# A change to a kernel

A Trainium2 kernel in raw Bass for eight cores. Each change is traced through the code before it is run; then its result is given, and at the end why.

## The inputs

From the reference program:

~~~python
D_MODEL = 1024
BATCH = 8
SEQ = 2048
DEPTH = 4
N_MIXERS = 3
N_A_LAYERS = (DEPTH + 2) // 3
N_B_LAYERS = (DEPTH + 1) // 3
N_C_LAYERS = DEPTH // 3
A_CHUNK = 128
A_GROUPS = 8
A_WIDTH = 3 * D_MODEL
A_GROUP_DIM = A_WIDTH // A_GROUPS
B_WIDTH = D_MODEL
B_WINDOWS = (2, 4, 8, 16)
B_GROUPS = len(B_WINDOWS)
B_GROUP_DIM = B_WIDTH // B_GROUPS
C_WIDTH = D_MODEL
C_KERNEL = 31
MLP_HIDDEN = 4 * D_MODEL
EPS = 1e-6
kernel_name = "interleaved_gmlp_pool_conformer_trunk"
def setup_inputs(seed: int = 0) -> dict:
    key = jax.random.key(seed)
    ks = iter(jax.random.split(key, 32))
    def nrm(shape, scale):
        return jax.random.normal(next(ks), shape, jnp.float32) * scale
    def gain(shape, noise=0.05):
        return 1.0 + nrm(shape, noise)
    na, nb, nc = N_A_LAYERS, N_B_LAYERS, N_C_LAYERS
    return {
        "x": nrm((BATCH, SEQ, D_MODEL), 1.0),
        "norm_mix": gain((DEPTH, D_MODEL)),
        "norm_mlp": gain((DEPTH, D_MODEL)),
        "norm_final": gain((D_MODEL,)),
        "a_w_in": nrm((na, D_MODEL, 2 * A_WIDTH), D_MODEL ** -0.5),
        "a_b_in": nrm((na, 2 * A_WIDTH), 0.01),
        "a_vn_g": gain((na, A_WIDTH)),
        "a_vn_b": nrm((na, A_WIDTH), 0.01),
        "a_w_s": nrm((na, A_GROUPS, A_CHUNK, A_CHUNK), A_CHUNK ** -0.5),
        "a_b_s": gain((na, A_GROUPS, A_CHUNK), 0.1),
        "a_w_out": nrm((na, A_WIDTH, D_MODEL), A_WIDTH ** -0.5),
        "b_w_in": nrm((nb, D_MODEL, B_WIDTH), D_MODEL ** -0.5),
        "b_w_grp": nrm((nb, B_GROUPS, B_GROUP_DIM, B_GROUP_DIM), B_GROUP_DIM ** -0.5),
        "b_b_grp": nrm((nb, B_GROUPS, B_GROUP_DIM), 0.01),
        "b_scale": gain((nb, B_WIDTH), 0.1),
        "b_w_out": nrm((nb, B_WIDTH, D_MODEL), B_WIDTH ** -0.5),
        "c_w_in": nrm((nc, D_MODEL, 2 * C_WIDTH), D_MODEL ** -0.5),
        "c_w_dw": nrm((nc, C_KERNEL, C_WIDTH), C_KERNEL ** -0.5),
        "c_b_dw": nrm((nc, C_WIDTH), 0.01),
        "c_ln_g": gain((nc, C_WIDTH)),
        "c_ln_b": nrm((nc, C_WIDTH), 0.01),
        "c_w_out": nrm((nc, C_WIDTH, D_MODEL), C_WIDTH ** -0.5),
        "m_w1": nrm((DEPTH, D_MODEL, MLP_HIDDEN), D_MODEL ** -0.5),
        "m_w2": nrm((DEPTH, MLP_HIDDEN, D_MODEL), MLP_HIDDEN ** -0.5),
    }
~~~

## The kernel

This version passes the check below. Parts that the changes do not touch are left out, as marked.

~~~python
import numpy as np
from contextlib import ExitStack
import concourse.bass as bass
import concourse.mybir as mybir
from concourse.bass_utils import run_bass_kernel_spmd
F32 = mybir.dt.float32
BF16 = mybir.dt.bfloat16
AF = mybir.ActivationFunctionType
ALU = mybir.AluOpType
D = 1024
KC = 8
AW = 3072
# ... lines 13 to 80 left out
def build_blocks(inp):
    f = {n: np.asarray(inp[n], dtype=np.float32) for n in DENSE}
    out = {n: rows(f[n]) for n in ("a_w_in", "b_w_in", "b_w_out", "c_w_in", "c_w_out", "m_w1")}
    out["m_w2"] = f["m_w2"].reshape(4, 8, 4, 128, D).transpose(0, 1, 3, 2, 4).reshape(4, 8, 128, 4096)
# ... lines 85 to 107 left out
class Engine:
# ... lines 109 to 112 left out
    def wait_ge(self, key):
        if key is None or self.marks.silent:
            return
        sem, n = self.marks.at[key]
        if self.seen.get(sem, 0) < n:
            self.seen[sem] = n
            self.e.wait_ge(self.marks.sems[sem], n)
class Ring:
# ... lines 121 to 127 left out
    def take(self, use, among=None):
        slot = next(s for s in self.order if among is None or s in among)
        self.order.remove(slot)
        self.order.append(slot)
        old, self.held[slot] = self.held[slot], use
# ... lines 133 to 143 stand in the diff
    dram = {}
    def din(name, shape):
        dram[name] = nc.dram_tensor(name, list(shape), F32, kind="ExternalInput").ap()
# ... lines 147 to 159 left out
    din("m_w1", (4, 8, 128, 4096))
    din("m_w2", (4, 8, 128, 4096))
    out_d = nc.dram_tensor("out", [D, S], F32, kind="ExternalOutput").ap()
    def sb(name, shape, dt, stack=es):
        return stack.enter_context(nc.sbuf_tensor(name, list(shape), dt))
    sem_names = ["x_in%d" % i for i in range(10)] + ["pv_in", "consts", "invc", "banks", "stat_mm", "squares", "presum", "log", "inv_root",
                 "inv", "h", "mh", "relu", "hidden", "x_sum", "brow", "v_bias", "masked", "wmb", "gain_bias", "gelu_v", "v_stat",
                 "aggr", "v_root", "v_inv", "v_norm", "gelu_u", "gate", "gated", "bsp", "halo", "p", "sums", "pooled", "grp",
                 "sig", "glu", "yT", "clear", "spread", "spread_p", "toep0", "toep1", "conv", "conv2", "acc", "mean", "var", "cinv", "cent", "z", "scaled"]
# ... lines 169 to 174 left out
    xT = sb("xT", (128, KC, S), F32)
    pv = sb("pv", (128, NPCOL), F32)
    ident = sb("ident", (128, 128), F32)
    onesf = sb("onesf", (128, 128), F32)
    cmask = sb("cmask", (128, 128), F32)
    invc = sb("invc", (128, 16), F32)
    onesm = sb("onesm", (128, 128), BF16)
    epst = sb("epst", (128, 1), F32)
    ring = [sb(f"ring{i}", (128, SLOT_ELEMS), BF16) for i in range(NSLOT)]
    sqb = [sb(f"rsq{i}", (128, 512), BF16) for i in range(NSQ)]
    sqsum = sb("sqsum", (128, 512), F32)
    sdb = [sb(f"rsd{i}", (128, 512), F32) for i in range(2)]
    hTp = [sb(f"hTp{i}", (128, KC, 512), BF16) for i in range(2)]
# ... lines 188 to 197 stand in the diff
        a_v = sb("a_v", (128, 4, AW), BF16, ph)
        a_wmb = sb("a_wmb", (128, 8, 128), BF16, ph)
        a_brow = sb("a_brow", (128, AW), BF16, ph)
        a_uT = sb("a_uT", (128, ACJ, 512), BF16, ph)
        a_gt = [sb(f"a_gt{i}", (128, 512), F32, ph) for i in range(2)]
        a_stats = sb("a_stats", (128, 4, 6, 6), F32, ph)
        a_mv = sb("a_mv", (128, 4, 2), F32, ph)
        a_sdv = sb("a_sdv", (128, 4), F32, ph)
        a_nmr = sb("a_nmr", (128, 4), F32, ph)
    uTf = a_uT[:].rearrange("p a b -> p (a b)")
    def f32_view(lo):
        return uTf[:, lo * 512:(lo + 4) * 512].bitcast(F32).rearrange("p (g t) -> p g t", g=8)
    a_wst, a_wmf, a_bsb = f32_view(0), f32_view(4), f32_view(8)
    a_bvr = uTf[0:1, 12 * 512:18 * 512]
    with ExitStack() as ph:
        b_pext = [sb(f"b_pext{i}", (128, KC, 528), F32, ph) for i in range(2)]
        b_tA = sb("b_tA", (128, KC, 528), F32, ph)
        b_tB = sb("b_tB", (128, 6, 528), F32, ph)
        b_pooled = sb("b_pooled", (128, KC, 512), BF16, ph)
        b_bsp = sb("b_bsp", (128, 8), F32, ph)
        b_fx = sb("b_fx", (128, 2, 16), F32, ph)
    with ExitStack() as ph:
        c_reg = sb("c_reg", (128, 32768), BF16, ph)
        c_y = sb("c_y", (128, 2, 512), BF16, ph)
        c_sg = [sb(f"c_sg{i}", (128, 512), F32, ph) for i in range(2)]
        c_rs1 = sb("c_rs1", (128, 512), F32, ph)
# ... lines 224 to 230 left out
    c_cT = [h[:].rearrange("p a b -> p (a b)").bitcast(F32) for h in hTp]
# ... lines 232 to 235 left out
    def slot(r, use):
        return r.of.get(use, 0) if mark.silent else r.of[use]
    def bank(use):
        return banks[slot(bank_ring, use)]
    def w_slot(use, a):
        s = ring[slot(w_ring, use)]
        return s[:].rearrange("p (a b) -> p a b", a=a)
    def c_acc(dc, tt):
        return c_low[:, tt, dc, :] if tt < 2 else c_up[:, dc, tt - 2, :]
    def mlp_free(l):
        return {0: ("s", l, 3, 23), 1: ("pooled", 3, 0), 2: ("cent", 1, 7)}[l % 3]
# ... lines 247 to 253 stand in the diff
            pe.wait_ge(("drained", old))
        return banks[i]
    def pe_stat(pe, k):
        bk = pe_take(pe, ("stat", k))
        for kc in range(KC):
            pe.wait_ge(("sq", k, kc))
            keys = [("sq_taken", k, kc)] + ([("stat", k)] if kc == 7 else [])
            pe.e.matmul(bk[:], lhsT=onesm[:], rhs=sqb[slot(sq_ring, (k, kc))][:], start=(kc == 0), stop=(kc == 7)).then_inc(*up("stat_mm", *keys))
    def pe_stat_sum(pe, k):
# ... lines 263 to 304 stand in the diff
    def pe_mixer_a(pe, l):
        def bias_rows():
            for vp in range(6):
                bk = pe_take(pe, ("bv", l, vp))
                pe.wait_ge(("bvr", l))
                pe.e.matmul(bk[:], lhsT=onesm[0:1, :], rhs=a_bvr[:, vp * 512:(vp + 1) * 512], start=True, stop=True).then_inc(*up("banks", ("bv", l, vp)))
        def v_part(tt):
            for vp in range(6):
                if tt == 0 and vp == 3:
                    for half in range(2):
                        bk = pe_take(pe, ("tr", l, half))
                        pe.wait_ge(("consts",))
                        pe.wait_ge(("wst", l))
                        for j in range(4):
                            tr = pe.e.transpose(out=bk[:, j * 128:(j + 1) * 128], in_=a_wst[:, half * 4 + j, :], identity=ident[:])
                        tr.then_inc(*up("banks", ("tr", l, half)))
                if tt == 0 and vp == 5:
                    for half in range(2):
                        bk = pe_take(pe, ("rs", l, half))
                        pe.wait_ge(("wmf", l, 1))
                        pe.e.matmul(bk[:], lhsT=onesf[:], rhs=a_wmf[:, half * 4:half * 4 + 4, :], start=True, stop=True).then_inc(
                            *up("banks", ("rs", l, half)))
                for c in range(4):
                    bk = pe_take(pe, ("v", l, tt, vp, c))
                    pe.wait_ge(("w", "wv", l, tt, vp))
                    pe.wait_ge(("h", l, tt, 7))
                    w = w_slot(("wv", l, tt, vp), 8)
                    for kc in range(KC):
                        mm = pe.e.matmul(bk[:], lhsT=hTp[tt % 2][:, kc, c * 128:(c + 1) * 128], rhs=w[:, kc, :], start=(kc == 0), stop=(kc == 7))
                    keys = [("v", l, tt, vp, c)] + ([("w_used", ("wv", l, tt, vp))] if c == 3 else [])
                    mm.then_inc(*up("banks", *keys))
        def u_group(tt, cj):
            bk = pe_take(pe, ("u", l, tt, cj))
            pe.wait_ge(("w", "wu", l, tt, cj // 4))
            pe.wait_ge(("h", l, tt, 7))
            w = w_slot(("wu", l, tt, cj // 4), 8)
            for kc in range(KC):
                mm = pe.e.matmul(bk[:], lhsT=w[:, kc, cj % 4 * 128:(cj % 4 + 1) * 128], rhs=hTp[tt % 2][:, kc, :], start=(kc == 0), stop=(kc == 7))
            keys = [("u", l, tt, cj)] + ([("w_used", ("wu", l, tt, cj // 4))] if cj % 4 == 3 else [])
            mm.then_inc(*up("banks", *keys))
        def s_group(tt, cj):
            bk = pe_take(pe, ("s", l, tt, cj))
            pe.wait_ge(("wmb", l))
            pe.wait_ge(("vn", l, tt, 3))
            for c in range(4):
                mm = pe.e.matmul(bk[:, c * 128:(c + 1) * 128], lhsT=a_v[:, c, cj * 128:(cj + 1) * 128], rhs=a_wmb[:, cj // 3, :], start=True, stop=True)
            mm.then_inc(*up("banks", ("s", l, tt, cj)))
        def o_part(tt):
            for dc in range(KC):
                bk = pe_take(pe, ("o", l, tt, dc))
                pe.wait_ge(("w", "wo", l, tt, dc // 2, 0))
                pe.wait_ge(("w", "wo", l, tt, dc // 2, 1))
                ws = [w_slot(("wo", l, tt, dc // 2, h), 16) for h in range(2)]
                for cj in range(ACJ):
                    pe.wait_ge(("gu", l, tt, cj))
                    mm = pe.e.matmul(bk[:], lhsT=ws[cj // 12][:, cj % 12, dc % 2 * 128:(dc % 2 + 1) * 128], rhs=a_uT[:, cj, :],
                                     start=(cj == 0), stop=(cj == 23))
                keys = [("o", l, tt, dc)] + ([("w_used", ("wo", l, tt, dc // 2, h)) for h in range(2)] if dc % 2 else [])
                mm.then_inc(*up("banks", *keys))
                if dc == 4 and tt + 2 < NT and (l == 0 or tt):
                    pe_stat_sum(pe, ("n", l, tt + 2))
                if tt == 3 and dc in (4, 7):
                    pe_stat_sum(pe, ("m", l, dc // 7))
# ... lines 368 to 371 left out
        if l == 3:
            pe_stat_sum(pe, ("n", l, 2))
        for tt in range(NT):
            lag = 2 if tt else 8
            for cj in range(ACJ):
                u_group(tt, cj)
                if l == 0 and tt == 0 and cj == 19:
                    pe_stat_sum(pe, ("n", l, 1))
# ... lines 380 to 386 left out
    def pe_mixer_b(pe, l):
        def p_part(tt):
            for dc in range(KC):
                bk = pe_take(pe, ("p", tt, dc))
                pe.wait_ge(("w", "bi", tt, dc // 4))
                pe.wait_ge(("h", l, tt, 7))
                w = w_slot(("bi", tt, dc // 4), 8)
                for kc in range(KC):
                    mm = pe.e.matmul(bk[:], lhsT=w[:, kc, dc % 4 * 128:(dc % 4 + 1) * 128], rhs=hTp[tt % 2][:, kc, :], start=(kc == 0), stop=(kc == 7))
                keys = [("p", tt, dc)] + ([("w_used", ("bi", tt, dc // 4))] if dc % 4 == 3 else [])
                mm.then_inc(*up("banks", *keys))
                if (tt, dc) == (0, 4):
                    pe_stat_sum(pe, ("n", l, 2))
                if (tt, dc) == (1, 7):
                    pe_stat_sum(pe, ("n", l, 3))
        def g_part(tt):
            wg = w_slot(("bg", tt), 16)
            for g in (3, 2, 1, 0):
                for ec in range(2):
                    bk = pe_take(pe, ("g", tt, g, ec))
                    pe.wait_ge(("w", "bg", tt))
                    pe.wait_ge(("pooled", tt, g))
                    for kk in range(2):
                        mm = pe.e.matmul(bk[:], lhsT=wg[:, g * 2 + kk, ec * 128:(ec + 1) * 128], rhs=b_pooled[:, 2 * g + kk, :], start=(kk == 0), stop=(kk == 1))
                    keys = [("g", tt, g, ec)] + ([("w_used", ("bg", tt))] if (g, ec) == (0, 1) else [])
                    mm.then_inc(*up("banks", *keys))
        def o_part(tt, h):
            for dc in range(4 * h, 4 * h + 4):
                bk = pe_take(pe, ("bo", tt, dc))
                pe.wait_ge(("w", "bo", tt, h))
                pe.wait_ge(("y2", tt, 0))
                w = w_slot(("bo", tt, h), 8)
                for kc in range(KC):
                    mm = pe.e.matmul(bk[:], lhsT=w[:, kc, dc % 4 * 128:(dc % 4 + 1) * 128], rhs=hTp[tt % 2][:, kc, :], start=(kc == 0), stop=(kc == 7))
                keys = [("bo", tt, dc)] + ([("w_used", ("bo", tt, h))] if dc % 4 == 3 else [])
                mm.then_inc(*up("banks", *keys))
# ... lines 423 to 427 left out
        for tt in range(NT):
# ... lines 429 to 431 left out
            if tt == 2:
                pe_stat_sum(pe, ("m", l, 0))
            o_part(tt, 1)
        pe_stat_sum(pe, ("m", l, 1))
    LOW, HIGH = (0, 1, 2, 3), (4, 5, 6, 7)
    def pe_mixer_c(pe, l):
        def glu(tt):
            for dc in range(KC):
                if tt < 2 and dc == 6:
                    pe_stat_sum(pe, ("n", l, tt + 2))
                for n in ("ca", "cg"):
                    bk = pe_take(pe, (n, tt, dc))
                    pe.wait_ge(("w", n, dc // 4))
                    pe.wait_ge(("h", l, tt, 7))
                    w = w_slot((n, dc // 4), 8)
                    for kc in range(KC):
                        mm = pe.e.matmul(bk[:], lhsT=w[:, kc, dc % 4 * 128:(dc % 4 + 1) * 128], rhs=hTp[tt % 2][:, kc, :], start=(kc == 0), stop=(kc == 7))
                    mm.then_inc(*up("banks", (n, tt, dc)))
        def conv(dc):
# ... lines 451 to 454 left out
            for j in range(4):
                bk = pe_take(pe, ("cv", dc, j), LOW)
                for c in range(8):
                    w0, w1 = (w_slot((n, dc % 2), 32)[:, j * 8 + c, :] for n in ("ca", "cg"))
                    pe.e.matmul(bk[:, c * 64:(c + 1) * 64], lhsT=w0, rhs=y[:, :, j * 8 + c], start=True, stop=False)
                    mm = pe.e.matmul(bk[:, c * 64 + 1:(c + 1) * 64], lhsT=w1, rhs=y[:, 0:63, j * 8 + c], start=False, stop=True)
                keys = [("w_used", (n, dc % 2)) for n in ("ca", "cg")] if j == 3 and dc > 5 else []
                mm.then_inc(*up("banks", ("cv", dc, j), *keys))
        def stat(bm, bq, tt, dc):
            for bk, n in ((bm, "cm"), (bq, "cq")):
                pe.wait_ge(("sq", (n, tt), dc))
                keys = [("sq_taken", (n, tt), dc)] + ([(n, tt)] if dc == 7 else [])
                pe.e.matmul(bk[:], lhsT=onesm[:], rhs=sqb[slot(sq_ring, ((n, tt), dc))][:], start=(dc == 0), stop=(dc == 7)).then_inc(
                    *up("stat_mm", *keys))
        def back01(tt):
            bm, bq = pe_take(pe, ("cm", tt + 2)), pe_take(pe, ("cq", tt + 2))
            bks = [pe_take(pe, ("co", tt, dc)) for dc in range(6)]
            for kc in range(KC):
                stat(bm, bq, tt + 2, kc)
                pe.wait_ge(("z", tt, kc))
                for dc in range(6):
                    pe.wait_ge(("w", "co", dc // 4))
                    w = w_slot(("co", dc // 4), 8)
                    mm = pe.e.matmul(bks[dc][:], lhsT=w[:, kc, dc % 4 * 128:(dc % 4 + 1) * 128], rhs=hTp[tt][:, kc, :], start=(kc == 0), stop=(kc == 7))
                    if kc == 7:
                        mm.then_inc(*up("banks", ("co", tt, dc)))
            back(tt, 6)
        def back(tt, first=0):
            for dc in range(first, KC):
                bk = pe_take(pe, ("co", tt, dc))
                pe.wait_ge(("z", tt, 7))
                w = w_slot(("co", dc // 4), 8)
                for kc in range(KC):
                    mm = pe.e.matmul(bk[:], lhsT=w[:, kc, dc % 4 * 128:(dc % 4 + 1) * 128], rhs=hTp[tt % 2][:, kc, :], start=(kc == 0), stop=(kc == 7))
                keys = [("co", tt, dc)] + ([("w_used", ("co", dc // 4))] if tt == 3 and dc % 4 == 3 else [])
                mm.then_inc(*up("banks", *keys))
# ... lines 491 to 495 left out
        for dc in range(KC + 2):
            if dc < KC:
                conv(dc)
            if dc > 1:
                for tt in range(2):
# ... lines 501 to 510 stand in the diff
        pe = Engine(e, mark)
        pe.wait_ge(("consts",))
        for l in range(4):
            (pe_mixer_a, pe_mixer_b, pe_mixer_c)[l % 3](pe, l)
            pe_mlp(pe, l)
    def act_squares(act, k, tt, v):
        for kc in range(KC):
            i, old = sq_ring.take((k, kc))
            if old is not None:
                act.wait_ge(("sq_taken", *old))
            act.wait_ge(("x", kc, tt, v))
            act.e.activation(out=sqb[i][:], in_=xs(kc, tt), func=AF.Square).then_inc(*up("squares", ("sq", k, kc)))
# ... lines 523 to 529 left out
    def act_norm_inv(act, k):
        i, old = sd_ring.take(k)
        act_inv(act, k, sdb[i][:], ("sd_used", old) if old is not None else None)
    def act_norm(act, k, tt, v):
        act_squares(act, k, tt, v)
        act_norm_inv(act, k)
    def act_prep_squares(act, l, tt):
# ... lines 537 to 567 stand in the diff
        def v_part(tt):
            for vp in range(6):
                if tt == 0 and vp == 3:
                    act.wait_ge(("wmf", l, 1))
# ... lines 572 to 586 left out
        if l == 0:
            act_norm(act, ("n", l, 0), 0, 0)
# ... lines 589 to 595 left out
        if l == 3:
            act_norm_inv(act, ("n", l, 2))
        for tt in range(NT):
            for cj in range(ACJ):
                u_group(tt, cj)
                if l == 0 and tt == 0 and cj == 10:
                    act_squares(act, ("n", l, 1), 1, 0)
                if l == 0 and tt == 0 and cj == 19:
                    act_norm_inv(act, ("n", l, 1))
            if tt + 1 < NT:
# ... lines 606 to 612 stand in the diff
        act_prep_inv(act, l, 0)
        act_prep_inv(act, l, 1)
    def act_mixer_b(act, l):
        bs = PCOLS["b_scale"]
        def p_part(tt):
            for dc in range(KC):
# ... lines 619 to 623 left out
                if (tt, dc) == (0, 5):
                    act_norm_inv(act, ("n", l, 2))
        def y_part(tt):
            for g in (3, 2, 1, 0):
                for ec in range(2):
                    oc = 2 * g + ec
                    act.wait_ge(("g", tt, g, ec))
                    act.wait_ge(("bsp",))
                    act.wait_ge(("bo", tt - 2, 7) if tt > 1 else ("p", tt + 2, 7))
                    keys = [("y2", tt, g)] if ec else []
# ... lines 634 to 640 stand in the diff
        y_part(0)
        p_part(3)
        y_part(1)
        y_part(2)
        act_prep_squares(act, l, 0)
        y_part(3)
        act_prep_inv(act, l, 0)
        act_prep_squares(act, l, 1)
        act_prep_inv(act, l, 1)
    def act_mixer_c(act, l):
        bd, lg, lb = PCOLS["c_bdw"], PCOLS["c_lng"], PCOLS["c_lnb"]
        def glu(tt):
            for dc in range(KC):
# ... lines 654 to 660 stand in the diff
                    *up("sig", ("sig", tt, dc), ("drained", ("cg", tt, dc))))
        def evict(dc):
            for j in (0, 1):
# ... lines 664 to 675 left out
        def moments(tt):
            act.wait_ge(("cm", tt))
            act.wait_ge(("cent", tt - 2, 7) if tt > 1 else ("sd_used", ("n", l, 3)))
# ... lines 679 to 687 left out
        def ln_chunk(tt, dc):
            act.wait_ge(("nr", tt, dc))
            act.wait_ge(("co", tt - 2, 7) if tt > 1 else ("acc", 7))
            act.e.activation(out=hTp[tt % 2][:, dc, :], in_=c_nr[dc % 2][:], func=AF.Silu, bias=pv[:, lb + dc:lb + dc + 1], scale=pv[:, lg + dc:lg + dc + 1]).then_inc(
# ... lines 692 to 696 left out
        for dc in range(KC):
# ... lines 698 to 701 left out
        for tt in range(2):
# ... lines 703 to 706 left out
        for tt in range(2):
# ... lines 708 to 713 left out
        for dc in range(KC):
            ln_chunk(2, dc)
            if dc == 1:
                act_prep_squares(act, l, 0)
        act_prep_inv(act, l, 0)
        for dc in range(KC):
            ln_chunk(3, dc)
# ... lines 721 to 729 stand in the diff
        for l in range(4):
            (act_mixer_a, act_mixer_b, act_mixer_c)[l % 3](act, l)
            act_mlp(act, l)
    def dve_norm(dve, k, l, tt, v, dst, free):
        sd = sdb[slot(sd_ring, k)]
        g = PCOLS[f"norm_mix{l}"]
        dve.wait_ge(("inv", k))
        dve.wait_ge(("pv",))
        dve.wait_ge(free)
        for kc in range(KC):
            dve.wait_ge(("x", kc, tt, v))
            keys = [("h", l, tt, kc)] + ([("sd_used", k)] if kc == 7 else [])
            dve.e.scalar_tensor_tensor(out=dst[:, kc, :], in0=xs(kc, tt), scalar=pv[:, g + kc:g + kc + 1], in1=sd[:], op0=ALU.mult, op1=ALU.mult).then_inc(
                *up("h", *keys))
    def dve_add(dve, use, dc, tt, v):
        dve.wait_ge(use)
        dve.wait_ge(("x", dc, tt, v - 1))
        dve.e.tensor_tensor(out=xs(dc, tt), in0=bank(use)[:], in1=xs(dc, tt), op=ALU.add).then_inc(
            *up("x_sum", ("x", dc, tt, v), ("drained", use)))
# ... lines 749 to 762 stand in the diff
    def dve_prep(dve, l, tt):
        g = PCOLS[f"norm_mlp{l}"]
        dve.wait_ge(mlp_free(l) if tt < 2 else None)
        dve.wait_ge(("x", 7, tt, xv(l)))
# ... lines 767 to 795 stand in the diff
        ia = l // 3
        vg, vb = PCOLS[f"a_vng{ia}"], PCOLS[f"a_vnb{ia}"]
        def v_part(tt):
            for vp in range(6):
# ... lines 800 to 816 left out
                for c in range(4):
                    bk = bank(("v", l, tt, vp, c))
                    dve.wait_ge(("v", l, tt, vp, c))
                    dve.wait_ge(("brow", l, vp))
                    dve.e.tensor_tensor(out=bk[:], in0=bk[:], in1=a_brow[:, vp * 512:(vp + 1) * 512], op=ALU.add).then_inc(*up("v_bias", ("vb", l, tt, vp, c)))
# ... lines 822 to 841 left out
        def s_group(tt, cj):
# ... lines 843 to 845 left out
            dve.e.scalar_tensor_tensor(out=gt[:].rearrange("p (a b) -> p a b", a=4), in0=bank(("s", l, tt, cj))[:].rearrange("p (a b) -> p a b", a=4),
                                       scalar=pv[:, vg + cj:vg + cj + 1], in1=a_S[:, cj:cj + 1, :].broadcast_to([128, 4, 128]), op0=ALU.mult, op1=ALU.add).then_inc(
                *up("gate", ("gate", l, tt, cj), ("drained", ("s", l, tt, cj))))
# ... lines 849 to 855 stand in the diff
        v_norm(0)
        for tt in range(NT):
            for cj in range(ACJ):
                s_group(tt, cj)
                if l == 0 and tt == 0 and cj == 14:
                    dve_norm(dve, ("n", l, 1), l, 1, v0, hTp[1], None)
# ... lines 862 to 864 left out
            if tt == 3:
                dve.wait_ge(("gate", l, 3, 23))
                dve_prep(dve, l, 0)
                dve_prep(dve, l, 1)
            for dc in range(KC):
                dve_add(dve, ("o", l, tt, dc), dc, tt, xv(l))
                if tt + 2 < NT and dc == 4:
# ... lines 872 to 878 stand in the diff
        def piece(tt, i):
            p, W = b_pext[tt % 2], 528
            if i == 0:
# ... lines 882 to 918 left out
        dve_norm(dve, ("n", l, 2), l, 2, v0, hTp[0], ("p", 0, 7))
        for i in range(8):
            piece(0, i)
        dve_norm(dve, ("n", l, 3), l, 3, v0, hTp[1], ("p", 1, 7))
        for i in range(8):
            piece(1, i)
        for tt in range(NT):
            for i in range(8):
                if tt + 2 < NT:
                    piece(tt + 2, i)
                dve_add(dve, ("bo", tt, i), i, tt, xv(l))
            if tt in (1, 2):
# ... lines 931 to 937 stand in the diff
            dve.wait_ge(("yT", tt, dc - 2) if dc > 1 else ("yT", tt - 1, dc + 6) if tt else None)
            dve.e.tensor_tensor(out=c_y[:, dc % 2, :], in0=bank(("ca", tt, dc))[:], in1=c_sg[dc % 2][:], op=ALU.mult).then_inc(
                *up("glu", ("glu", tt, dc), ("drained", ("ca", tt, dc))))
            dve.wait_ge(("glu", tt, dc))
            dve.e.transpose(out=c_yT[dc][:, tt * 16:(tt + 1) * 16, :].rearrange("p b c -> p (b c)"), in_=c_y[:, dc % 2, :]).then_inc(*up("yT", ("yT", tt, dc)))
        def clear(i):
            dve.wait_ge(("cg", 3, 3 + 4 * i))
            for n in ("ca", "cg"):
                dve.e.memset(w_slot((n, i), 32).rearrange("p a b -> p (a b)").bitcast(F32), 0.0).then_inc(*up("clear", ("clear", n, i)))
        def spread(dc, q):
            lo, hi = 32 * q, 32 * q + 32
            for part, n in enumerate(("ca", "cg")):
# ... lines 950 to 952 left out
                src = w_slot(("toep", dc), 4)[lo:hi, 2 * (dc % 2) + part, :].rearrange("p (c t) -> p c t", t=32)
                keys = [("spread", dc, q)] if part else []
                dve.e.tensor_copy(out=w_slot((n, dc % 2), 32)[lo:hi, :, lo:hi], in_=src).then_inc(*up("spread", *keys))
# ... lines 956 to 965 left out
        def ln_head(tt):
# ... lines 967 to 970 left out
            dve.e.tensor_tensor(out=tmp[:], in0=c_mean[tt % 2][:], in1=c_mean[tt % 2][:], op=ALU.mult).then_inc(*up("var", ("mm", tt)))
            dve.wait_ge(("mm", tt))
            dve.e.tensor_tensor(out=rs, in0=rs, in1=tmp[:], op=ALU.subtract).then_inc(*up("var", ("var", tt)))
        def ln_chunk(tt, dc):
# ... lines 975 to 979 left out
            dve.e.scalar_tensor_tensor(out=nr[:], in0=c_acc(dc, tt), scalar=pv[:, bd + dc:bd + dc + 1], in1=c_mean[tt % 2][:],
                                       op0=ALU.add, op1=ALU.subtract).then_inc(*up("cent", ("cent", tt, dc)))
            dve.wait_ge(("cent", tt, dc))
            dve.wait_ge(("cinv", tt))
            dve.e.tensor_tensor(out=nr[:], in0=nr[:], in1=c_rs[tt % 2], op=ALU.mult).then_inc(*up("cent", ("nr", tt, dc)))
        def back(tt):
            for dc in range(KC):
                dve_add(dve, ("co", tt, dc), dc, tt, xv(l))
        dve.wait_ge(before(l, False))
        for tt in range(NT):
# ... lines 990 to 996 left out
            if tt < 2:
                dve_norm(dve, ("n", l, tt + 2), l, tt + 2, v0, hTp[tt], ("cg", tt, 7))
# ... lines 999 to 1001 left out
        for dc in range(KC):
# ... lines 1003 to 1006 left out
        for tt in range(NT):
            if tt in (0, 2):
                ln_head(tt)
                ln_head(tt + 1)
# ... lines 1011 to 1024 stand in the diff
        for l in range(4):
            (dve_mixer_a, dve_mixer_b, dve_mixer_c)[l % 3](dve, l)
            dve_mlp(dve, l)
    def load(pool, use, src):
        i, old = w_ring.take(use)
        if old is not None:
            pool.wait_ge(("w_used", old))
        pool.e.dma_start(out=ring[i][:, 0:src.shape[-1]], in_=src, max_dma_last_dim=8192).then_inc(*up("w_in%d" % i, ("w", *use), by=16))
    def sum_squares(pool, k):
        for kc in range(1, KC):
            s = sqb[slot(sq_ring, (k, kc))]
            pool.wait_ge(("sq", k, kc))
            if kc == 1:
                pool.wait_ge(last_sum[0])
            else:
                pool.wait_ge(("part", k, kc - 1))
            keys = [("sq_taken", k, kc), ("part", k, kc)] if kc < 7 else [("sum", k)]
            if kc == 1:
                keys.append(("sq_taken", k, 0))
            pool.e.tensor_tensor(out=s[:] if kc == 7 else sqsum[:], in0=sqb[slot(sq_ring, (k, 0))][:] if kc == 1 else sqsum[:], in1=s[:], op=ALU.add).then_inc(
# ... lines 1045 to 1063 stand in the diff
    def pool_mixer_a(pool, l):
        ia = l // 3
        w_in, w_out = dram["a_w_in"][ia], dram["a_w_out"][ia]
        def v_part(tt):
            for vp in range(6):
                load(pool, ("wv", l, tt, vp), w_in[6 + vp])
                if tt == 0 and l == 3 and vp in (0, 1, 3):
                    sum_squares(pool, ("n", l, (vp + 1) // 2))
                if (l, tt, vp) == (0, 1, 1):
                    sum_squares(pool, ("n", l, 1))
        if l == 3:
            pool.wait_ge(before(2, True))
        pool.e.dma_start(out=a_bvr, in_=dram["a_b_in"][ia:ia + 1, AW:2 * AW], max_dma_last_dim=8192).then_inc(*up("bv_in%d" % ia, ("bvr", l), by=16))
# ... lines 1077 to 1080 left out
        for tt in range(NT):
            for q in range(6):
                load(pool, ("wu", l, tt, q), w_in[q])
            if tt + 1 < NT:
                v_part(tt + 1)
            for dp in range(4):
                for h in range(2):
                    load(pool, ("wo", l, tt, dp, h), w_out[dp, h])
                    if (dp, h) == (3, 0) and tt < 2 and (l == 0 or tt):
                        sum_squares(pool, ("n", l, tt + 2))
                    if (dp, h) == (3, 0) and tt == 3:
                        sum_squares(pool, ("m", l, 0))
    def pool_mixer_b(pool, l):
        def p_part(tt):
            for h in range(2):
                load(pool, ("bi", tt, h), dram["b_w_in"][0, h])
                if 2 * tt + h in (0, 1, 3, 5):
                    sum_squares(pool, ("n", l, {0: 0, 1: 1, 3: 2, 5: 3}[2 * tt + h]))
        def o_part(tt, h):
            load(pool, ("bo", tt, h), dram["b_w_out"][0, h])
        def g_part(tt):
            load(pool, ("bg", tt), dram["b_w_grp"][0])
# ... lines 1103 to 1107 left out
        for tt in range(NT):
            o_part(tt, 0)
            if tt == 3:
                sum_squares(pool, ("m", l, 0))
# ... lines 1112 to 1114 left out
    def pool_mixer_c(pool, l):
        for h in range(2):
            for n, o in (("ca", 0), ("cg", D)):
                load(pool, (n, h), dram["c_w_in"][0, o // 512 + h])
                if (n, h) != ("ca", 1):
                    sum_squares(pool, ("n", l, {("ca", 0): 0, ("cg", 0): 1, ("cg", 1): 2}[n, h]))
        i, old = w_ring.take(("toep", 0))
        pool.wait_ge(("w_used", old))
        for dc in range(KC):
            w_ring.of[("toep", dc)] = i
        def toep(dc):
            pool.wait_ge(("spread", dc - 2, 1) if dc > 1 else None)
            pool.wait_ge(("spread", dc - 2, 3) if dc > 1 else None)
            pool.e.dma_start(out=ring[i][:, dc % 2 * 2048:(dc % 2 + 1) * 2048], in_=dram["toep"][:, dc, :], max_dma_last_dim=8192).then_inc(
                *up("toep%d" % (dc % 2), ("toep", dc), by=16))
        def spread(dc, q):
            lo, hi = 32 * q, 32 * q + 32
            for part, n in enumerate(("ca", "cg")):
# ... lines 1133 to 1135 left out
                src = w_slot(("toep", dc), 4)[lo:hi, 2 * (dc % 2) + part, :].rearrange("p (c t) -> p c t", t=32)
                keys = ([("spread", dc, q)] + ([("w_used", ("toep", 0))] if dc == 7 else [])) if part else []
                if q == 0:
                    keys = keys[:1]
                pool.e.tensor_copy(out=w_slot((n, dc % 2), 32)[lo:hi, :, lo:hi], in_=src).then_inc(*up("spread_p", *keys))
        toep(0)
        toep(1)
        sum_squares(pool, ("n", l, 3))
        for dc in range(KC):
# ... lines 1145 to 1148 left out
        for h in range(2):
            load(pool, ("co", h), dram["c_w_out"][0, h])
# ... lines 1151 to 1165 left out
    def sp_program(e):
        sp = Engine(e, mark)
        def load_x(tt, after):
            sp.wait_ge(after)
            n = 1 if tt else 2
            for h in range(2 * n):
                k = 4 // n
                sp.e.dma_start(out=xT[:, h * k:h * k + k, tt * 512:(tt + 1) * 512],
                               in_=dram["x"][h * k * 128:(h + 1) * k * 128, tt * 512:(tt + 1) * 512].rearrange("(kc p) s -> p kc s", p=128)).then_inc(
                    *up("x_in%d" % (tt * 2 + 2 + h if tt else h), *[("x", h * k + j, tt, 0) for j in range(k)], by=16))
        def spatial(l):
            ia = l // 3
            sp.wait_ge(before(2, True) if l else ("inv", ("n", 0, 0)))
            sp.e.dma_start(out=a_wst, in_=dram["a_w_s"][ia].rearrange("g t s -> t g s")).then_inc(*up("ws_in%d" % ia, ("wst", l), by=16))
            sp.e.dma_start(out=a_bsb.rearrange("p g t -> p (g t)"), in_=dram["a_b_s"][ia].partition_broadcast(128)).then_inc(
                *up("bs_in%d" % ia, ("bsb", l), by=16))
        load_x(0, None)
        sp.e.dma_start(out=pv[:], in_=dram["pvec"]).then_inc(*up("pv_in", ("pv",), by=16))
# ... lines 1184 to 1188 left out
        for tt in range(NT):
# ... lines 1190 to 1193 left out
        for tt in range(NT):
# ... lines 1195 to 1227 left out
~~~

## The check

Each version is built for the chip and then run in the instruction-level simulator with its race detector on. The run must end, and the outputs must be finite and agree with the reference within bounds. A version can fail by a data race, a semaphore race, a deadlock, NaN or inf, wrong values, a read of memory that it has not written, or a refusal by the build. The simulator fills memory that was never written with NaN and refuses most reads of bytes that still belong to an earlier tile.

## Change 1, to the kernel above

~~~diff
--- before.py
+++ after.py
@@ -133,11 +133,11 @@
         self.of[use] = slot
         return slot, old
 NT = 4
-UNITS = [(2 * q + e, 2 * p + j) for q in range(4) for p in range(2) for e in range(2) for j in range(2)]
+UNITS = [(q, tt) for q in range(4) for tt in range(4)]
 S = 512 * NT
 PHASES = ("a0", "m0", "b1", "m1", "c2", "m2", "a3", "m3")
-def xv(l, fb=None):
-    return 9 * l + (1 if fb is None else 2 + fb)
+def xv(l, q=None):
+    return 5 * l + (1 if q is None else 2 + q)
 def build_program():
     nc = bass.Bass("TRN2", target_bir_lowering=False)
     es = ExitStack()
@@ -188,10 +188,11 @@
     banks = [es.enter_context(nc.psum_tensor(f"bank{i}", [128, 512], F32)) for i in range(8)]
     with ExitStack() as ph:
         m_rs01 = sb("m_rs01", (128, 2, 512), F32, ph)
-        m_aT = [sb(f"m_aT{i}", (128, 4, 512), BF16, ph) for i in range(2)]
+        m_aT0 = sb("m_aT0", (128, 8, 512), BF16, ph)
         m_rl = [sb(f"m_rl{i}", (128, 512), F32, ph) for i in range(2)]
         h_all = [sb(f"m_hT{i}", (128, KC, 512), BF16, ph) for i in range(2)] + hTp
         m_rs23 = sb("m_rs23", (128, 2, 512), F32, ph)
+        m_aT = [m_aT0, sb("m_aT1", (128, 8, 512), BF16, ph)]
     m_rstd = [m_rs01[:, 0, :], m_rs01[:, 1, :], m_rs23[:, 0, :], m_rs23[:, 1, :]]
     with ExitStack() as ph:
         a_S = sb("a_S", (128, ACJ, 128), F32, ph)
@@ -247,7 +248,7 @@
     def before(l, mlp):
         if mlp:
             return ("x", 7, 3, xv(l))
-        return ("x", 7, 3, xv(l - 1, 7)) if l else None
+        return ("x", 7, 3, xv(l - 1, 3)) if l else None
     def pe_take(pe, use, among=None):
         i, old = bank_ring.take(use, among)
         if old is not None:
@@ -263,42 +264,43 @@
         bk = pe_take(pe, ("stat", k))
         pe.wait_ge(("sum", k))
         pe.e.matmul(bk[:], lhsT=onesm[:], rhs=sqb[slot(sq_ring, (k, 7))][:], start=True, stop=True).then_inc(*up("stat_mm", ("sq_taken", k, 7), ("stat", k)))
-    def pe_w1(pe, l, i):
-        fb, tt = UNITS[i]
-        for fc in range(4):
+    def pe_w1(pe, l, i, lo=0, hi=8):
+        q, tt = UNITS[i]
+        for fc in range(lo, hi):
+            use = ("w1", l, 2 * q + fc // 4)
             bk = pe_take(pe, ("w1", l, i, fc))
-            pe.wait_ge(("w", "w1", l, fb))
+            pe.wait_ge(("w", *use))
             pe.wait_ge(("mh", l, tt, 7))
-            w = w_slot(("w1", l, fb), 8)
+            w = w_slot(use, 8)
             for kc in range(KC):
-                mm = pe.e.matmul(bk[:], lhsT=w[:, kc, fc * 128:(fc + 1) * 128], rhs=h_all[tt][:, kc, :],
+                mm = pe.e.matmul(bk[:], lhsT=w[:, kc, fc % 4 * 128:(fc % 4 + 1) * 128], rhs=h_all[tt][:, kc, :],
                                  start=(kc == 0), stop=(kc == 7))
-            keys = [("w1", l, i, fc)] + ([("w_used", ("w1", l, fb))] if tt == 3 and fc == 3 else [])
+            keys = [("w1", l, i, fc)] + ([("w_used", use)] if tt == 3 and fc % 4 == 3 else [])
             mm.then_inc(*up("banks", *keys))
     def pe_w2(pe, l, i):
-        fb, tt = UNITS[i]
+        q, tt = UNITS[i]
         for dc in range(KC):
             bk = pe_take(pe, ("w2", l, i, dc))
-            pe.wait_ge(("w", "w2", l, fb))
-            pe.wait_ge(("aT", l, i, 3))
-            w = w_slot(("w2", l, fb), 4)
-            for fc in range(4):
-                mm = pe.e.matmul(bk[:], lhsT=w[:, fc, dc * 128:(dc + 1) * 128], rhs=m_aT[i % 2][:, fc, :],
-                                 start=(fc == 0), stop=(fc == 3))
-            keys = [("w2", l, i, dc)] + ([("w_used", ("w2", l, fb))] if tt == 3 and dc == 7 else [])
+            for fc in range(8):
+                use = ("w2", l, 2 * q + fc // 4)
+                pe.wait_ge(("w", *use))
+                pe.wait_ge(("aT", l, i, fc))
+                mm = pe.e.matmul(bk[:], lhsT=w_slot(use, 4)[:, fc % 4, dc * 128:(dc + 1) * 128], rhs=m_aT[i % 2][:, fc, :],
+                                 start=(fc == 0), stop=(fc == 7))
+            keys = [("w2", l, i, dc)] + ([("w_used", ("w2", l, 2 * q + h)) for h in range(2)] if tt == 3 and dc == 7 else [])
             mm.then_inc(*up("banks", *keys))
     def pe_mlp(pe, l):
-        first = 2 if l == 2 else 0
+        first = 1 if l == 2 else 0
         if first == 0:
             pe_w1(pe, l, 0)
-        for i in range(32):
-            if first <= i + 1 < 32:
+        for i in range(16):
+            if first <= i + 1 < 16:
                 pe_w1(pe, l, i + 1)
-            if i in (2, 3):
-                pe_stat_sum(pe, ("m", l, i))
-            if i in (29, 31):
-                pe_stat_sum(pe, ("n", l + 1, (i - 29) // 2) if l < 3 else ("f", 3, (i - 29) // 2))
+            if i in (13, 15):
+                pe_stat_sum(pe, ("n", l + 1, (i - 13) // 2) if l < 3 else ("f", 3, (i - 13) // 2))
             pe_w2(pe, l, i)
+            if i in (0, 1):
+                pe_stat_sum(pe, ("m", l, i + 2))
         if l == 3:
             pe_stat(pe, ("f", 3, 2))
             pe_stat(pe, ("f", 3, 3))
@@ -501,10 +503,10 @@
                     stat(*held[tt], tt, dc - 2)
         back01(0)
         back01(1)
-        pe_w1(pe, l, 0)
+        pe_w1(pe, l, 0, 0, 4)
         pe_stat_sum(pe, ("m", l, 0))
         back(2)
-        pe_w1(pe, l, 1)
+        pe_w1(pe, l, 0, 4, 8)
         pe_stat_sum(pe, ("m", l, 1))
         back(3)
     def pe_program(e):
@@ -537,31 +539,33 @@
         act_squares(act, ("m", l, tt), tt, xv(l))
     def act_prep_inv(act, l, tt):
         act_inv(act, ("m", l, tt), m_rstd[tt], mlp_free(l) if tt < 2 else ("cent", 3, 7) if l == 2 else None)
-    def act_w1(act, l, i):
-        for fc in range(4):
+    def act_w1(act, l, i, lo=0, hi=8):
+        for fc in range(lo, hi):
             act.wait_ge(("rl", l, i, fc))
-            act.wait_ge(("w2", l, i - 2, 7) if i > 1 else None)
+            act.wait_ge(("w2", l, i - 2, 7) if i > 1 else ("cent", 3, 7) if l == 2 and i == 1 else None)
             act.e.activation(out=m_aT[i % 2][:, fc, :], in_=m_rl[fc % 2][:], func=AF.Square).then_inc(*up("hidden", ("aT", l, i, fc)))
     def act_mlp(act, l):
-        first = 2 if l == 2 else 0
+        first = 1 if l == 2 else 0
         if first == 0:
             act_w1(act, l, 0)
-        for i in range(32):
-            if first <= i + 1 < 32:
+        for i in range(16):
+            if i == 0:
+                act_prep_squares(act, l, 2)
+            if first <= i + 1 < 16:
                 act_w1(act, l, i + 1)
-            if i in (2, 3):
-                act_prep_inv(act, l, i)
-            if i in (1, 2):
-                act_prep_squares(act, l, i + 1)
-            if i in (29, 31):
-                act_norm_inv(act, ("n", l + 1, (i - 29) // 2) if l < 3 else ("f", 3, (i - 29) // 2))
-            if i in (28, 29):
-                act_squares(act, ("n", l + 1, i - 28) if l < 3 else ("f", 3, i - 28), i - 28, xv(l, 7))
+            if i == 0:
+                act_prep_squares(act, l, 3)
+            if i in (0, 1):
+                act_prep_inv(act, l, i + 2)
+            if i in (13, 15):
+                act_norm_inv(act, ("n", l + 1, (i - 13) // 2) if l < 3 else ("f", 3, (i - 13) // 2))
+            if i in (12, 13):
+                act_squares(act, ("n", l + 1, i - 12) if l < 3 else ("f", 3, i - 12), i - 12, xv(l, 3))
         if l < 3:
-            act_squares(act, ("n", l + 1, 2), 2, xv(l, 7))
+            act_squares(act, ("n", l + 1, 2), 2, xv(l, 3))
         else:
-            act_norm(act, ("f", 3, 2), 2, xv(3, 7))
-            act_norm(act, ("f", 3, 3), 3, xv(3, 7))
+            act_norm(act, ("f", 3, 2), 2, xv(3, 3))
+            act_norm(act, ("f", 3, 3), 3, xv(3, 3))
     def act_mixer_a(act, l):
         ia = l // 3
         bu = PCOLS[f"a_bu{ia}"]
@@ -606,7 +610,7 @@
                 v_part(tt + 1)
                 v_root(tt + 1)
             if tt + 2 < NT and (l == 0 or tt):
-                act_norm(act, ("n", l, tt + 2), tt + 2, 0 if l == 0 else xv(l - 1, 7))
+                act_norm(act, ("n", l, tt + 2), tt + 2, 0 if l == 0 else xv(l - 1, 3))
         act_prep_squares(act, l, 0)
         act_prep_squares(act, l, 1)
         act.wait_ge(("gate", l, 3, 23))
@@ -634,7 +638,7 @@
                     act.e.activation(out=hTp[tt % 2][:, oc, :], in_=bank(("g", tt, g, ec))[:], func=AF.Identity, bias=b_bsp[:, oc:oc + 1],
                                      scale=pv[:, bs + oc:bs + oc + 1]).then_inc(*up("grp", ("drained", ("g", tt, g, ec)), *keys))
         p_part(0)
-        act_squares(act, ("n", l, 3), 3, xv(l - 1, 7))
+        act_squares(act, ("n", l, 3), 3, xv(l - 1, 3))
         p_part(1)
         act_norm_inv(act, ("n", l, 3))
         p_part(2)
@@ -654,7 +658,7 @@
                 if tt < 2 and dc == 7:
                     act_norm_inv(act, ("n", l, tt + 2))
                     if tt == 0:
-                        act_squares(act, ("n", l, 3), 3, xv(l - 1, 7))
+                        act_squares(act, ("n", l, 3), 3, xv(l - 1, 3))
                 act.wait_ge(("cg", tt, dc))
                 act.wait_ge(("glu", tt, dc - 2) if dc > 1 else ("glu", tt - 1, dc + 6) if tt else before(l, False))
                 act.e.activation(out=c_sg[dc % 2][:], in_=bank(("cg", tt, dc))[:], func=AF.Sigmoid).then_inc(
@@ -721,9 +725,9 @@
             if dc == 1:
                 act_prep_squares(act, l, 1)
             if dc == 3:
-                act_w1(act, l, 0)
+                act_w1(act, l, 0, 0, 4)
         act_prep_inv(act, l, 1)
-        act_w1(act, l, 1)
+        act_w1(act, l, 0, 4, 8)
     def act_program(e):
         act = Engine(e, mark)
         act.wait_ge(("consts",))
@@ -749,14 +753,14 @@
     def dve_after(dve, l, tt):
         if l < 3:
             if tt < 2:
-                dve_norm(dve, ("n", l + 1, tt), l + 1, tt, xv(l, 7), hTp[tt], ("w1", l, 30 + tt, 3))
+                dve_norm(dve, ("n", l + 1, tt), l + 1, tt, xv(l, 3), hTp[tt], ("w1", l, 14 + tt, 7))
             return
         k = ("f", 3, tt)
         sd = sdb[slot(sd_ring, k)]
         g = PCOLS["norm_final"]
         dve.wait_ge(("inv", k))
         for kc in range(KC):
-            dve.wait_ge(("x", kc, tt, xv(3, 7)))
+            dve.wait_ge(("x", kc, tt, xv(3, 3)))
             keys = [("y", kc, tt)] + ([("sd_used", k)] if kc == 7 else [])
             dve.e.scalar_tensor_tensor(out=xs(kc, tt), in0=xs(kc, tt), scalar=pv[:, g + kc:g + kc + 1], in1=sd[:], op0=ALU.mult, op1=ALU.mult).then_inc(
                 *up("scaled", *keys))
@@ -767,29 +771,30 @@
         for kc in range(KC):
             dve.e.tensor_scalar(out=h_all[tt][:, kc, :], in0=xs(kc, tt), scalar1=pv[:, g + kc:g + kc + 1], scalar2=None, op0=ALU.mult).then_inc(
                 *up("mh", ("mh", l, tt, kc)))
-    def dve_w1(dve, l, i):
-        fb, tt = UNITS[i]
-        for fc in range(4):
+    def dve_w1(dve, l, i, lo=0, hi=8):
+        q, tt = UNITS[i]
+        for fc in range(lo, hi):
             dve.wait_ge(("w1", l, i, fc))
             dve.wait_ge(("inv", ("m", l, tt)))
-            dve.wait_ge(("aT", l, i, fc - 2) if fc > 1 else ("aT", l, i - 1, fc + 2) if i else mlp_free(l))
+            dve.wait_ge(("aT", l, i, fc - 2) if fc > 1 else ("aT", l, i - 1, fc + 6) if i else mlp_free(l))
             dve.e.scalar_tensor_tensor(out=m_rl[fc % 2][:], in0=bank(("w1", l, i, fc))[:], scalar=0.0, in1=m_rstd[tt], op0=ALU.max, op1=ALU.mult).then_inc(
                 *up("relu", ("rl", l, i, fc), ("drained", ("w1", l, i, fc))))
     def dve_mlp(dve, l):
-        first = 2 if l == 2 else 0
+        first = 1 if l == 2 else 0
         if first == 0:
             dve_w1(dve, l, 0)
-        for i in range(32):
-            fb, tt = UNITS[i]
-            if first <= i + 1 < 32:
+        for i in range(16):
+            q, tt = UNITS[i]
+            if i == 0:
+                dve_prep(dve, l, 2)
+            if first <= i + 1 < 16:
                 dve_w1(dve, l, i + 1)
-            if i in (1, 2):
-                dve_prep(dve, l, i + 1)
-            if i == 30:
-                dve_after(dve, l, 0)
+            if i == 0:
+                dve_prep(dve, l, 3)
+            if i in (14, 15):
+                dve_after(dve, l, i - 14)
             for dc in range(KC):
-                dve_add(dve, ("w2", l, i, dc), dc, tt, xv(l, fb))
-        dve_after(dve, l, 1)
+                dve_add(dve, ("w2", l, i, dc), dc, tt, xv(l, q))
         dve_after(dve, l, 2)
         dve_after(dve, l, 3)
     def dve_mixer_a(dve, l):
@@ -849,7 +854,7 @@
             dve.wait_ge(("gate", l, tt, cj))
             dve.wait_ge(("gelu", l, tt, cj))
             dve.e.tensor_tensor(out=a_uT[:, cj, :], in0=gt[:], in1=a_uT[:, cj, :], op=ALU.mult).then_inc(*up("gated", ("gu", l, tt, cj)))
-        v0 = 0 if l == 0 else xv(l - 1, 7)
+        v0 = 0 if l == 0 else xv(l - 1, 3)
         if l == 0:
             dve_norm(dve, ("n", l, 0), l, 0, v0, hTp[0], None)
         v_part(0)
@@ -872,7 +877,7 @@
                     dve_norm(dve, ("n", l, tt + 2), l, tt + 2, v0, hTp[tt % 2], ("u", l, tt, 23))
     def dve_mixer_b(dve, l):
         bg, bs = PCOLS["b_bgrp"], PCOLS["b_scale"]
-        v0 = xv(l - 1, 7)
+        v0 = xv(l - 1, 3)
         def halo(tt):
             dve.wait_ge(("pext", tt - 1, 7))
             dve.e.tensor_copy(out=b_pext[tt % 2][:, :, 0:16], in_=b_pext[(tt - 1) % 2][:, :, 512:528]).then_inc(*up("halo", ("halo", tt)))
@@ -931,7 +936,7 @@
                 dve_prep(dve, l, tt - 1)
     def dve_mixer_c(dve, l):
         bd = PCOLS["c_bdw"]
-        v0 = xv(l - 1, 7)
+        v0 = xv(l - 1, 3)
         def glu(tt, dc):
             dve.wait_ge(("ca", tt, dc))
             dve.wait_ge(("sig", tt, dc))
@@ -1011,14 +1016,14 @@
             for dc in range(KC):
                 ln_chunk(tt, dc)
                 if tt == 3 and dc == 3:
-                    dve_w1(dve, l, 0)
+                    dve_w1(dve, l, 0, 0, 4)
                 if tt and dc == (3 if tt == 3 else 1):
                     back(tt - 1)
             if tt == 1:
                 dve_prep(dve, l, 0)
             if tt == 2:
                 dve_prep(dve, l, 1)
-        dve_w1(dve, l, 1)
+        dve_w1(dve, l, 0, 4, 8)
         back(3)
     def dve_program(e):
         dve = Engine(e, mark)
@@ -1045,19 +1050,21 @@
                 *up("presum", *keys))
         last_sum[0] = ("sum", k)
     def pool_mlp(pool, l):
-        for fb in range(8):
-            load(pool, ("w1", l, fb), dram["m_w1"][l, fb])
-            if fb == 0 and l % 3 == 0:
-                sum_squares(pool, ("m", l, 1))
-            if fb == 1 and l == 1:
-                sum_squares(pool, ("m", l, 1))
-            if fb == 1 and l == 2:
-                sum_squares(pool, ("m", l, 0))
-                sum_squares(pool, ("m", l, 1))
-            if fb == 2:
-                sum_squares(pool, ("m", l, 2))
-                sum_squares(pool, ("m", l, 3))
-            load(pool, ("w2", l, fb), dram["m_w2"][l, fb])
+        for q in range(4):
+            for h in range(2):
+                load(pool, ("w1", l, 2 * q + h), dram["m_w1"][l, 2 * q + h])
+                if (q, h) == (0, 0) and l % 3 == 0:
+                    sum_squares(pool, ("m", l, 1))
+                if (q, h) == (0, 1) and l == 1:
+                    sum_squares(pool, ("m", l, 1))
+                if (q, h) == (0, 1) and l == 2:
+                    sum_squares(pool, ("m", l, 0))
+                    sum_squares(pool, ("m", l, 1))
+                if (q, h) == (1, 0):
+                    sum_squares(pool, ("m", l, 2))
+                    sum_squares(pool, ("m", l, 3))
+            for h in range(2):
+                load(pool, ("w2", l, 2 * q + h), dram["m_w2"][l, 2 * q + h])
         if l == 3:
             sum_squares(pool, ("f", 3, 0))
             sum_squares(pool, ("f", 3, 1))
~~~

### Trace

1. The hunks, in order.
   - `UNITS` becomes 16 pairs (q, tt); `xv` goes from stride 9 to stride 5.
   - SBUF: `m_aT0` is (128,8,512) BF16, and `m_aT1`, the same size, is allocated after `m_rs23`.
   - `before` now ends at `xv(l - 1, 3)`.
   - `pe_w1` and `pe_w2` run 8 hidden chunks per unit, over weight blocks 2q and 2q+1; `pe_mlp` moves the statistics matmuls.
   - Mixer c on PE, ACT and DVE issues unit 0 in two halves, where it issued units 0 and 1.
   - ACT: squares, inverses and `act_w1` are re-placed, with a new `("cent", 3, 7)` wait.
   - DVE: `dve_prep`, `dve_w1`, `dve_after` and the adds are re-placed; each `v0` is renumbered.
   - Pool: load order is w1, w1, w2, w2 per q.

2. Version numbers. For l=1 the mixer adds at xv(1)=6 and waits on version 5, which is xv(0,3)=0+2+3. The MLP then adds 7, 8, 9, 10; mixer 2 adds 11. In general `v-1` for the mixer is 5l, equal to xv(l-1,3). The chain has no gap or collision. The printed uses of `xv(l, 7)` are all replaced; untouched lines left out cannot be judged.

3. Space and layout. MLP bytes per partition: rs01 0–4096, aT0 4096–12288, m_rl 12288–16384, two h tiles to 32768, rs23 to 36864, aT1 36864–45056. aT0 replaces two 4096-byte tiles exactly, so rl, h and rs23 stay where they were. Phase a, from the same base as the stacks suggest: a_S to 12288, a_v to 36864, a_wmb to 38912, a_brow to 45056, then a_uT. So aT1 newly overlaps a_wmb and a_brow and stops where a_uT begins. That matters because `a_bvr` and `a_wst` (inside a_uT) are loaded under `before(2, True)`, which only covers the end of mixer 2. They miss aT1 by zero bytes of overlap.

4. Does mixer a of layer 3 overwrite aT1 while unit 15 is read? a_brow is filled from the `bv` banks, and `bias_rows` is PE work issued after all of `pe_mlp(2)`. The Trainium skill's TensorE page says matmuls complete in program order, so a `bv` increment follows the last read of aT1. a_wmb derives from `wmf`, which needs the `tr` transposes, also later on PE. The copying lines are left out, but their data cannot exist earlier. No overlap follows from the printed lines.

5. The other direction, layers 0 and 3: `act_w1(1)` has no explicit wait, but waits on `("rl", l, 1, fc)`, DVE work after `("w1", l, 1, fc)`, which is after every `s_group` matmul; v_bias precedes it on DVE. Ordered.

6. Phase b: aT1 lies in `b_tA` (33792–50688). DVE runs `piece` after its layer-0 adds, each waiting on `("w2", 0, 15, dc)`, so aT1 is read out first. At the MLP of layer 1, rl of unit 1 comes after all pieces in DVE order. Any use of `b_tA` elsewhere is in lines left out.

7. Phase c: c_reg spans 0–65536, so aT1 lands under accumulators. The new branch `("cent", 3, 7) if l == 2 and i == 1` waits for the last centred read of them, the same guard that rs23 carries. Unit 0's chunks 4–7 fall at 8192–12288, where the old second aT tile was written at the same point. On entry to mixer c, `dve.wait_ge(before(l, False))` waits for version xv(1,3), hence w2(15). Closed both ways.

8. Weight ring. Could the sums hang behind a load? In the old order the first MLP w1 block was released at unit 5, while stat m2 stood at i=2 and followed five loads; that code passes, so NSLOT is at least 5. New: w1_0, w1_1, w2_0, w2_1, w1_2 are again five loads before sums m2 and m3. None needs an MLP release. At five slots, w1_3 takes w1_0, released in `pe_w1(3)`; w2_7 takes w2_4, released in `pe_w2(11)`; the next mixer's second load takes w1_6, released in `pe_w1(15)` at i=14, before stat n1 at i=15. More slots only ease this.

9. Start of MLP, by hand. ACT: w1(0), squares m2, w1(1), squares m3, inv m2; i=1: w1(2), inv m3. PE: w1(0), w1(1), w2(0), stat m2, w1(2), w2(1), stat m3. DVE: w1(0), prep 2, w1(1), prep 3, adds 0, w1(2). `dve_w1(2)` needs inv m2, which needs stat m2, which needs w2(0) to issue; its banks are drained by `dve_w1(1)` first. stat m2 takes the bank of w2(0,0), drained by adds 0. Even with 8 square slots, m3 waits on stat m2, whose inputs ACT has already issued. No cycle.

10. Middle trip, i=6: `pe_w1(7)` takes the eight banks of w2(5), drained by adds 5. `dve_w1(7, 0)` waits aT(6,6), fc=1 waits aT(6,7), fc=2 waits aT(7,0): correct for two m_rl tiles. `act_w1(7)` waits w2(5,7), the last reader of aT1. `pe_w2` waits `("aT", l, i, fc)` per chunk and starts/stops at 0 and 7, one group per bank.

11. Last trips. i=12: ACT squares n0 after adds 12. i=13: PE stat n0 after w1(14); ACT inv n0, then squares n1 after adds 13, which need w2(13). The bank of stat n0 is retaken at w2(13,7), drained by inv n0, already reachable. i=14: `dve_after(0)` waits w1(14,7) before writing hTp[0], which is h_all[2]. i=15: stat n1 precedes w2(15); `dve_after(1)` needs inv n1 and w1(15,7), both available; adds 15 follow. Layer 3 scales x in place only after its final version and inverse.

12. Hazards of earlier prep: hTp[0] is written after `("x", 7, 2, xv(l))`, so after the mixer's output matmuls of tile 2; tile 3 likewise, and for mixer a the u matmuls precede those. Does an MLP add overwrite x while ACT squares it? Adds of unit 2 come after `dve_w1(2)`, which waits inv m2, hence all its squares. Closed.

13. Layer 2's halves: w1 blocks 0 and 1 are loaded before sums m0 and m1; PE asks block 1 in the second half only. Four banks, a stat, eight backs, four banks: the same take count as before. `first = 1` then resumes at unit 1 on all three engines.

14. Forecast: no fault appears. The riskiest new access is aT1 over phase c's accumulators, closed by the `("cent", 3, 7)` wait, with its end meeting a_uT exactly. What remains is unseen lines.

Verdict before the run: it passes the check (chance of passing: 88 in 100).

### Result

The version passed the check. It also gave the right result on a Trainium2 chip.

## Why change 1 passed

A near version deadlocked:

~~~text
DeadlockException: Deadlock detected!
simulate(): machine quiescent with 5 timeline(s) still parked — deadlock:
  Core 0: DVE waits for ACT, ACT waits for PE, PE waits for DVE.
  Core 0: DVE is stuck at I-7982 (EventSemaphore, just before kernel.py:985): z (Sem160) is 24 and must be >= 25. ACT I-3287 (Activation, kernel.py:695) would add 1, but comes 6 instructions after I-3281, where ACT is stuck; 7 more instructions would add to it.
[cut]
~~~

From that version to this one (the hunks that bear on the fault; 6 others are left out):

~~~diff
--- before.py
+++ after.py
@@ -265,7 +265,7 @@
         pe.wait_ge(("sum", k))
         pe.e.matmul(bk[:], lhsT=onesm[:], rhs=sqb[slot(sq_ring, (k, 7))][:], start=True, stop=True).then_inc(*up("stat_mm", ("sq_taken", k, 7), ("stat", k)))
-    def pe_w1(pe, l, i):
+    def pe_w1(pe, l, i, lo=0, hi=8):
         q, tt = UNITS[i]
-        for fc in range(8):
+        for fc in range(lo, hi):
             use = ("w1", l, 2 * q + fc // 4)
             bk = pe_take(pe, ("w1", l, i, fc))
@@ -504,8 +504,8 @@
         back01(0)
         back01(1)
-        pe_w1(pe, l, 0)
+        pe_w1(pe, l, 0, 0, 4)
         pe_stat_sum(pe, ("m", l, 0))
         back(2)
-        pe_w1(pe, l, 1)
+        pe_w1(pe, l, 0, 4, 8)
         pe_stat_sum(pe, ("m", l, 1))
         back(3)
@@ -1017,5 +1017,5 @@
                 ln_chunk(tt, dc)
                 if tt == 3 and dc == 3:
-                    dve_w1(dve, l, 0)
+                    dve_w1(dve, l, 0, 0, 4)
                 if tt and dc == (3 if tt == 3 else 1):
                     back(tt - 1)
~~~

The weakest place is mixer c of layer 2, where `pe_w1(pe, l, 0, 0, 4)` stands before `pe_stat_sum(pe, ("m", l, 0))`. Eight PSUM banks are taken in rotation, and a bank returns only when its use is drained. Four chunks and the statistic take five banks, none drained by `dve_w1` first.

The near version issued `pe_w1(pe, l, 0)` with `range(8)`. The statistic was then the ninth take, on the bank of chunk 0, which only `dve_w1` drains. `dve_w1` waits on `("inv", ("m", l, tt))`, and that inverse needs the statistic. This is a closed cycle on any schedule.

The message fits. z at 24 means tiles 0 to 2 are finished. DVE wants 25, likely inside `ln_chunk(3, 2)` (the line is left out), because two `c_nr` buffers alternate; so it never reaches `dve_w1` after dc 3. ACT is stuck six instructions before z(3,0), likely in `act_prep_inv(act, l, 0)`; "7 more" are the rest of tile 3.

In the passing version the second half comes after `back(2)`, whose banks DVE drains after the first half. The old kernel was protected by units of four chunks. The rule comes from the code; the message confirms a cycle among the three engines.

The trace in hindsight. The forecast was right. Step 13 touched the deciding place: "Four banks, a stat, eight backs, four banks" is correct up to there, with a second statistic and `back(3)` following. It compared the count with the old kernel and did not set it against eight banks or follow the drain to `dve_w1`, so the main danger was closed only in part; step 14 ranked the `m_aT1` overlay higher.



Step 4 guessed how a_brow and a_wmb are filled, step 6 left other uses of b_tA open, and step 8 inferred the slot count. The pass, in the simulator and on the chip, shows no harm from these in the runs made.

To carry over. When a unit of matmuls grows and a statistic follows it in the same bank rotation, count the takes up to the statistic against the number of banks, and check whether draining the reused bank itself waits for that statistic.
